# Transposed projection of the compressed K/V branch, with block assembly straight from SBUF

A Trainium2 kernel in Tile, reviewed for correctness before it was run.

## The reference

~~~python
import math
import jax, jax.numpy as jnp
from jax import lax
import numpy as np
D_MODEL = 1024
BATCH = 1
SEQ = 256
DEPTH = 2
N_A_LAYERS = DEPTH // 2
N_B_LAYERS = DEPTH - N_A_LAYERS
D_FF = 2816
CONV_WIDTH = 3
N_HEADS = 16
N_KV_GROUPS = 4
HEADS_PER_GROUP = N_HEADS // N_KV_GROUPS
HEAD_DIM = D_MODEL // N_HEADS
N_BRANCH = 3
CMP_BLOCK = 32
CMP_STRIDE = 16
CMP_HIDDEN = 2 * HEAD_DIM
SLC_BLOCK = 64
N_SELECT = 16
WINDOW = 512
Q_BLOCK = 128
N_BUCKETS = 32
MAX_EXACT = N_BUCKETS // 2
MAX_DISTANCE = 4096
EPS = 1e-6
NEG = -1e30
BIG = 1e30
kernel_name = "yoco_shortconv_nsa_macaron"
def rmsnorm(x, g):
    xf = x.astype(jnp.float32)
    y = xf * lax.rsqrt(jnp.mean(xf * xf, axis=-1, keepdims=True) + EPS)
    return (y * g.astype(jnp.float32)).astype(x.dtype)
def swiglu_ffn(x, w_in, w_out):
    gate, up = jnp.split(x @ w_in, 2, axis=-1)
    return (jax.nn.silu(gate) * up) @ w_out
def rel_bucket(rel):
    n = jnp.maximum(rel, 0)
    nf = jnp.maximum(n, 1).astype(jnp.float32)
    large = MAX_EXACT + (jnp.log(nf / MAX_EXACT) / math.log(MAX_DISTANCE / MAX_EXACT)
                         * (N_BUCKETS - MAX_EXACT)).astype(jnp.int32)
    large = jnp.minimum(large, N_BUCKETS - 1)
    return jnp.where(n < MAX_EXACT, n, large)
def short_conv_mixer(x, w_in, conv_w, w_out):
    b_gate, c_gate, v = jnp.split(x @ w_in, 3, axis=-1)
    u = c_gate * v
    y = lax.conv_general_dilated(u, conv_w[:, None, :], window_strides=(1,),
                                 padding=[(CONV_WIDTH - 1, 0)],
                                 dimension_numbers=('NWC', 'WIO', 'NWC'),
                                 feature_group_count=D_MODEL)
    return (b_gate * y) @ w_out
def compress(raw, pe, w1, w2):
    bsz, s = raw.shape[0], raw.shape[1]
    nc = (s - CMP_BLOCK) // CMP_STRIDE + 1
    idx = jnp.arange(nc)[:, None] * CMP_STRIDE + jnp.arange(CMP_BLOCK)[None, :]
    blk = raw[:, idx] + pe[None, None, :, None, :]
    blk = blk.transpose(0, 3, 1, 2, 4).reshape(bsz, N_KV_GROUPS, nc, CMP_BLOCK * HEAD_DIM)
    return jax.nn.gelu(blk @ w1) @ w2
def shared_kv(h, kv_norm, w_kv, k_norm, pe_k, pe_v, w1_k, w2_k, w1_v, w2_v):
    bsz, s, _ = h.shape
    kv = (rmsnorm(h, kv_norm) @ w_kv).reshape(bsz, s, N_BRANCH, 2, N_KV_GROUPS, HEAD_DIM)
    k_c = rmsnorm(compress(kv[:, :, 0, 0], pe_k, w1_k, w2_k), k_norm[0])
    v_c = compress(kv[:, :, 0, 1], pe_v, w1_v, w2_v)
    ns = s // SLC_BLOCK
    k_s = rmsnorm(kv[:, :, 1, 0], k_norm[1]).transpose(0, 2, 1, 3).reshape(bsz, N_KV_GROUPS, ns, SLC_BLOCK, HEAD_DIM)
    v_s = kv[:, :, 1, 1].transpose(0, 2, 1, 3).reshape(bsz, N_KV_GROUPS, ns, SLC_BLOCK, HEAD_DIM)
    pad = ((0, 0), (0, 0), (WINDOW, 0), (0, 0))
    k_w = jnp.pad(rmsnorm(kv[:, :, 2, 0], k_norm[2]).transpose(0, 2, 1, 3), pad)
    v_w = jnp.pad(kv[:, :, 2, 1].transpose(0, 2, 1, 3), pad)
    return k_c, v_c, k_s, v_s, k_w, v_w
def masked_softmax(s, mask):
    return jax.nn.softmax(jnp.where(mask, s.astype(jnp.float32), NEG), axis=-1)
def nsa_mixer(x, w_q, q_norm, w_o, rel_bias, kv):
    k_c, v_c, k_s, v_s, k_w, v_w = kv
    bsz, s, _ = x.shape
    G, HG, dh = N_KV_GROUPS, HEADS_PER_GROUP, HEAD_DIM
    proj = x @ w_q
    q = rmsnorm(proj[..., :N_HEADS * dh].reshape(bsz, s, G, HG, dh), q_norm)
    q = q.transpose(0, 2, 3, 1, 4)
    gates = jax.nn.sigmoid(proj[..., N_HEADS * dh:].astype(jnp.float32))
    gates = gates.reshape(bsz, s, G, HG, N_BRANCH).transpose(0, 2, 3, 1, 4).astype(x.dtype)
    nc, ns = k_c.shape[2], k_s.shape[2]
    n_sel = min(N_SELECT, ns)
    scale = HEAD_DIM ** -0.5
    c_start = jnp.arange(nc) * CMP_STRIDE
    c_end = c_start + CMP_BLOCK - 1
    s_start = jnp.arange(ns) * SLC_BLOCK
    overlap = (jnp.clip(jnp.minimum(c_start[:, None] + CMP_BLOCK, s_start[None, :] + SLC_BLOCK)
                        - jnp.maximum(c_start[:, None], s_start[None, :]), 0) / CMP_STRIDE).astype(jnp.float32)
    bias_grp = rel_bias.reshape(N_BUCKETS, G, HG).transpose(1, 0, 2)
    bi = jnp.arange(bsz)[:, None, None, None]
    gi = jnp.arange(G)[None, :, None, None]
    blk_ids = jnp.arange(ns)
    def head_bias(rel):
        return rel_bias[rel_bucket(rel)].reshape(rel.shape + (G, HG)).transpose(2, 3, 0, 1)
    def block(qb):
        q0 = qb * Q_BLOCK
        qblk = lax.dynamic_slice_in_dim(q, q0, Q_BLOCK, axis=3)
        gblk = lax.dynamic_slice_in_dim(gates, q0, Q_BLOCK, axis=3)
        t = q0 + jnp.arange(Q_BLOCK)
        rel_c = t[:, None] - c_end[None, :]
        s_c = jnp.einsum('bghqd,bgnd->bghqn', qblk, k_c) * scale + head_bias(rel_c)
        p_c = masked_softmax(s_c, rel_c >= 0)
        p_c = jnp.where((t >= CMP_BLOCK - 1)[:, None], p_c, 0.0)
        o_c = jnp.einsum('bghqn,bgnd->bghqd', p_c.astype(v_c.dtype), v_c)
        imp = jnp.einsum('bghqn,nj->bgqj', p_c, overlap)
        blk_t = t // SLC_BLOCK
        valid = blk_ids[None, :] <= blk_t[:, None]
        forced = ((blk_ids[None, :] == 0) | (blk_ids[None, :] == blk_t[:, None])
                  | (blk_ids[None, :] == blk_t[:, None] - 1))
        score = jnp.where(valid, jnp.where(forced, BIG, imp), NEG)
        _, idx = lax.top_k(score, n_sel)
        k_sel = k_s[bi, gi, idx].reshape(bsz, G, Q_BLOCK, n_sel * SLC_BLOCK, dh)
        v_sel = v_s[bi, gi, idx].reshape(bsz, G, Q_BLOCK, n_sel * SLC_BLOCK, dh)
        pos = (idx[..., None] * SLC_BLOCK + jnp.arange(SLC_BLOCK)).reshape(bsz, G, Q_BLOCK, n_sel * SLC_BLOCK)
        rel_s = t[None, None, :, None] - pos
        bias_s = bias_grp[gi, rel_bucket(rel_s)].transpose(0, 1, 4, 2, 3)
        s_s = jnp.einsum('bghqd,bgqkd->bghqk', qblk, k_sel) * scale + bias_s
        p_s = masked_softmax(s_s, (rel_s >= 0)[:, :, None])
        o_s = jnp.einsum('bghqk,bgqkd->bghqd', p_s.astype(v_sel.dtype), v_sel)
        k_wb = lax.dynamic_slice_in_dim(k_w, q0, Q_BLOCK + WINDOW, axis=2)
        v_wb = lax.dynamic_slice_in_dim(v_w, q0, Q_BLOCK + WINDOW, axis=2)
        s_pos = q0 - WINDOW + jnp.arange(Q_BLOCK + WINDOW)
        rel_w = t[:, None] - s_pos[None, :]
        mask_w = (rel_w >= 0) & (rel_w < WINDOW) & (s_pos >= 0)[None, :]
        s_w = jnp.einsum('bghqd,bgkd->bghqk', qblk, k_wb) * scale + head_bias(rel_w)
        p_w = masked_softmax(s_w, mask_w)
        o_w = jnp.einsum('bghqk,bgkd->bghqd', p_w.astype(v_wb.dtype), v_wb)
        return gblk[..., 0:1] * o_c + gblk[..., 1:2] * o_s + gblk[..., 2:3] * o_w
    out = lax.map(block, jnp.arange(s // Q_BLOCK))
    out = out.transpose(1, 0, 4, 2, 3, 5).reshape(bsz, s, N_HEADS * dh)
    return out @ w_o
def setup_inputs(seed: int = 0) -> dict:
    key = jax.random.key(seed)
    ks = jax.random.split(key, 32)
    def w(k, shape, fan_in):
        return jax.random.normal(k, shape, jnp.float32) * (fan_in ** -0.5)
    def gain(k, shape):
        return 1.0 + 0.02 * jax.random.normal(k, shape, jnp.float32)
    q_cols = N_HEADS * HEAD_DIM + N_BRANCH * N_HEADS
    kv_cols = N_BRANCH * 2 * N_KV_GROUPS * HEAD_DIM
    return {
        'x': jax.random.normal(ks[0], (BATCH, SEQ, D_MODEL), jnp.float32),
        'ffn1_norm': gain(ks[1], (DEPTH, D_MODEL)),
        'ffn1_w_in': w(ks[2], (DEPTH, D_MODEL, 2 * D_FF), D_MODEL),
        'ffn1_w_out': w(ks[3], (DEPTH, D_FF, D_MODEL), D_FF),
        'mix_norm': gain(ks[4], (DEPTH, D_MODEL)),
        'ffn2_norm': gain(ks[5], (DEPTH, D_MODEL)),
        'ffn2_w_in': w(ks[6], (DEPTH, D_MODEL, 2 * D_FF), D_MODEL),
        'ffn2_w_out': w(ks[7], (DEPTH, D_FF, D_MODEL), D_FF),
        'conv_w_in': w(ks[8], (N_A_LAYERS, D_MODEL, 3 * D_MODEL), D_MODEL),
        'conv_w': w(ks[9], (N_A_LAYERS, CONV_WIDTH, D_MODEL), CONV_WIDTH),
        'conv_w_out': w(ks[10], (N_A_LAYERS, D_MODEL, D_MODEL), D_MODEL),
        'attn_w_q': w(ks[11], (N_B_LAYERS, D_MODEL, q_cols), D_MODEL),
        'attn_q_norm': gain(ks[12], (N_B_LAYERS, HEAD_DIM)),
        'attn_w_o': w(ks[13], (N_B_LAYERS, N_HEADS * HEAD_DIM, D_MODEL), N_HEADS * HEAD_DIM),
        'kv_norm': gain(ks[14], (D_MODEL,)),
        'w_kv': w(ks[15], (D_MODEL, kv_cols), D_MODEL),
        'k_norm': gain(ks[16], (N_BRANCH, HEAD_DIM)),
        'cmp_pe_k': 0.1 * jax.random.normal(ks[17], (CMP_BLOCK, HEAD_DIM), jnp.float32),
        'cmp_pe_v': 0.1 * jax.random.normal(ks[18], (CMP_BLOCK, HEAD_DIM), jnp.float32),
        'cmp_w1_k': w(ks[19], (CMP_BLOCK * HEAD_DIM, CMP_HIDDEN), CMP_BLOCK * HEAD_DIM),
        'cmp_w2_k': w(ks[20], (CMP_HIDDEN, HEAD_DIM), CMP_HIDDEN),
        'cmp_w1_v': w(ks[21], (CMP_BLOCK * HEAD_DIM, CMP_HIDDEN), CMP_BLOCK * HEAD_DIM),
        'cmp_w2_v': w(ks[22], (CMP_HIDDEN, HEAD_DIM), CMP_HIDDEN),
        'rel_bias': 0.5 * jax.random.normal(ks[23], (N_BUCKETS, N_HEADS), jnp.float32),
    }
def reference(x, ffn1_norm, ffn1_w_in, ffn1_w_out, mix_norm, ffn2_norm, ffn2_w_in, ffn2_w_out,
              conv_w_in, conv_w, conv_w_out, attn_w_q, attn_q_norm, attn_w_o,
              kv_norm, w_kv, k_norm, cmp_pe_k, cmp_pe_v, cmp_w1_k, cmp_w2_k, cmp_w1_v, cmp_w2_v,
              rel_bias):
    h = x
    kv = None
    for i in range(DEPTH):
        if i == N_A_LAYERS:
            kv = shared_kv(h, kv_norm, w_kv, k_norm, cmp_pe_k, cmp_pe_v,
                           cmp_w1_k, cmp_w2_k, cmp_w1_v, cmp_w2_v)
        h = h + 0.5 * swiglu_ffn(rmsnorm(h, ffn1_norm[i]), ffn1_w_in[i], ffn1_w_out[i])
        hn = rmsnorm(h, mix_norm[i])
        if i < N_A_LAYERS:
            h = h + short_conv_mixer(hn, conv_w_in[i], conv_w[i], conv_w_out[i])
        else:
            j = i - N_A_LAYERS
            h = h + nsa_mixer(hn, attn_w_q[j], attn_q_norm[j], attn_w_o[j], rel_bias, kv)
        h = h + 0.5 * swiglu_ffn(rmsnorm(h, ffn2_norm[i]), ffn2_w_in[i], ffn2_w_out[i])
    return h
_drawn_inputs = setup_inputs
def setup_inputs(seed=0):
    import zlib
    import numpy as np
    out = dict(_drawn_inputs(seed))
    spreads = {}
    factors = {'ffn1_norm': 4.085,
     'ffn2_norm': 6.673,
     'attn_q_norm': 8.0,
     'kv_norm': 8.0,
     'k_norm': 8.0,
     'cmp_pe_k': 8.0,
     'cmp_pe_v': 24.432}
    for name, (base, spread) in spreads.items():
        noise = np.random.default_rng([zlib.crc32(name.encode()), seed]).standard_normal(out[name].shape)
        drawn = base * np.exp(spread * noise) if base else spread * noise
        out[name] = __import__('jax').numpy.asarray(drawn.astype(out[name].dtype))
    for name, factor in factors.items():
        out[name] = (out[name] * factor).astype(out[name].dtype)
    return out
~~~

## The kernel before

This version passed the check below.

Parts that the change does not touch are left out, as marked.

~~~python
import math
import numpy as np
import concourse.bass as bass
import concourse.tile as tile
from concourse import mybir
from concourse._compat import with_exitstack
F32 = mybir.dt.float32
F32R = mybir.dt.float32r
I32 = mybir.dt.int32
AF = mybir.ActivationFunctionType
ALU = mybir.AluOpType
AX = mybir.AxisListType
P = 128
T = 256
D = 1024
FF = 2816
NF = FF // P
ND = D // P
EPS = 1e-6
NEG = -1e30
NB = 32
OHW = 512
G_FFN1, G_MIX, G_FFN2, G_KV, G_CONV, G_Q, G_K = 0, 16, 32, 48, 56, 80, 81
S_PE, S_W2, S_ID, S_CM, S_N = 0, 32, 160, 288, 289
G_N = 84
KW = 768
NWARM = 8
GROUPS = ((0,), (1,), (2,), (3,), (4, 5), (6, 7))
EARLY = (4, 5)
SQUARES = ((1,), (3,))
NBUF = 6
CHUNK = 2048
ORDER = """
SQ_0_0 SQ_0_1 GT GC RD_0_0 GA RD_0_1 PW_0 F F NW_0 F F WA_0 QM_0_0 F QM_0_1 QT_0 WD_0 QC_0 F GX S_0 F M_0_0 F WA_1
E_0_0 M_0_1 SQ_1_0 F F SQ_1_1 WD_1 E_0_1 S_1 RD_1_0 RD_1_1 M_1_1 GE PW_1 NW_1 WA_2 E_1_1 R_0_0 F F F QM_1_0 QM_1_1 GD
F M_1_0 QT_1 QC_1 E_1_0 CM_0 N_0_0 CX_0 F F SQ_2_0 SQ_2_1 R_1_1 R_0_1 N_1_1 WD_2 N_0_1 S_2 F T_0_0 RD_2_0 WA_3 RD_2_1
M_2_0 PW_2 F F M_2_1 CE_0 WA_4 F E_2_1 CR_0 F R_1_0 C_0_0_d T_1_1 F F E_2_0 C_1_1_d T_0_1 H_0 CG_0 NW_2 F C_0_1_d WA_5
S_3 R_2_0 QM_2_0 N_1_0 T_1_0 QM_2_1 SQ_3_0 N_2_0 SQ_3_1 RD_3_0 RD_3_1 CH_0 M_3_0 M_3_1 CI_0 PW_3 NW_3 QT_2 C_1_0 R_2_1
QC_2 CL_0 CM_1 E_3_1 H_1 T_2_0 N_2_1 S_4 C_2_0 CH_1_d E_3_0 CP_0 R_3_1 M_4_1 T_2_1 C_2_1 M_4_0 R_3_0 QM_3_0 CX_1
QM_3_1 H_2 S_5 CE_1 N_3_1 CPC_0_d E_4_0 CR_1 T_3_1 C_3_1 CH_2_d WA_6 QT_3 QC_3 N_3_0 CG_1 V_0 T_3_0 H_3 R_4_0 O_0 CI_1
M_5_1 M_5_0 S_6 CH_3_d E_4_1 P_0 V_1 E_5_0 CL_1 N_4_0 T_4_0 CM_2 M_6_1 CX_2 C_3_0_d CE_2 R_4_1 CR_2 CP_1 CPC_1_d
C_4_0_d N_4_1 V_3 R_5_0 E_5_1 T_4_1 N_5_0 H_4 M_6_0 O_1 CH_4_d CG_2 S_7 E_6_0 C_4_1 CI_2 E_6_1 P_1 V_2 CL_2 R_5_1
M_7_1 O_2 R_6_0 CP_2 O_3 N_6_0 N_5_1_d CPC_2_d P_2 V_4 O_4 T_6_0 T_5_0 T_5_1 P_3 WD_3 P_4 R_6_1 E_7_1 WO_0_a H_5
C_5_1_d CH_5 M_7_0 CM_3 N_6_1 C_5_0_d WO_1_a T_6_1 CX_3 R_7_1 H_6 CE_3 V_5 C_6_0 E_7_0 WD_4 N_7_1_d T_7_1 CR_3 CG_3
WA_7 WO_2_a C_6_1_d R_7_0 N_7_0_d WD_5 T_7_0 CI_3 WO_3_a C_7_0 WD_6 O_5 CL_3 CH_6 C_7_1 CP_3 CPC_3 V_6 H_7 P_5 WA_8
O_6 WD_7 CH_7 P_6 V_7 WO_0_b O_7 WD_8 WO_1_b P_7 WO_3_b WA_9 WO_0_c WO_1_c WO_2_b WO_2_c WO_3_c WD_9
"""
@with_exitstack
def trunk(ctx, tc, A, out):
    nc = tc.nc
    ve, ac, pe, po, sy = nc.vector, nc.scalar, nc.tensor, nc.gpsimd, nc.sync
    cp = ctx.enter_context(tc.tile_pool(name="cp", bufs=1))
    sb = ctx.enter_context(tc.tile_pool(name="sb", bufs=1))
    ps = ctx.enter_context(tc.tile_pool(name="ps", bufs=1, space=bass.MemoryType.PSUM))
    dr = ctx.enter_context(tc.tile_pool(name="dr", bufs=1, space=bass.MemoryType.DRAM))
    ctx.enter_context(tc.manual_schedule())
    uid = [0]
    def mk(shape, tag, bufs, dt=F32, pool=None):
        uid[0] += 1
        return (pool or sb).tile(list(shape), dt, tag=tag, name=f"{tag}_{uid[0]}", bufs=bufs)
    def one(shape, name, dt=F32):
        return cp.tile(list(shape), dt, tag=name, name=name)
    def bank(shape=(P, 512)):
        return mk(shape, "a", 4, pool=ps)
    def bank2():
        return mk([P, 2, 512], "mm", 2, pool=ps)
    def act(shape=(P, 512), dt=F32R):
        return mk(shape, "act", 22, dt)
    def t2(shape=(P, 512), dt=F32):
        return mk(shape, "t2", 7, dt)
# ... lines 71 to 74 left out
    class Halves:
        def __init__(self):
            self.t = [act(), act()]
        def __getitem__(self, at):
            c = at[1]
            return self.t[c.start // 512][at[0], c.start % 512:c.start % 512 + c.stop - c.start]
    class Stream:
        def __init__(self):
            self.src, self.where, self.units = [], [], []
            self.loaded = self.at = self.freed = 0
            self.stage = {}
            self.half = []
            self.spare, self.gone = set(), 0
            self.limit, self.cap = NBUF, 1 << 20
        def add(self, src, lo=0, hi=None, joint=0):
            hi = src.shape[1] if hi is None else hi
            while lo < hi:
                n = min(CHUNK, hi - lo)
                for u in range(max(n // 1024, 1)):
                    self.where.append((len(self.src), u, joint))
                self.src.append(src[:, lo:lo + n])
                lo += n
        def load(self, c):
            while self.loaded <= min(c, len(self.src) - 1):
                st = mk([P, CHUNK], "ws", 3)
                src = self.src[self.loaded]
                sy.dma_start(st[:, :src.shape[1]], src)
                self.stage[self.loaded] = st
                self.loaded += 1
        def room(self):
            i = len(self.units) + len(self.half)
            if i >= min(len(self.where), self.cap):
                return False
            return i in self.spare or i - sum(s < i for s in self.spare) < self.freed + self.limit
        def high(self):
            if not self.room():
                return
            i = len(self.units) + len(self.half)
            c, u, joint = self.where[i]
            self.load(c)
            src = self.stage[c][:, u * 1024:min((u + 1) * 1024, self.src[c].shape[1])]
            if joint:
                parts = []
                n = src.shape[1] // joint
                for x, tag in enumerate(("wh", "wl")[:-(-n // 4) if joint == P else 1]):
                    k = 4 if joint == P else n
                    t = mk([P, k, 2, joint], tag, NBUF, F32R)
                    v = src[:, x * k * joint:(x + 1) * k * joint].rearrange("p (k m) -> p k m", k=k)
                    ac.copy(t[:, :, 0], v)
                    parts.append((v, t))
                self.half.append(parts)
            elif i in self.spare:
                h = Halves()
                for x in range(2):
                    ac.copy(h.t[x], src[:, x * 512:(x + 1) * 512])
                self.half.append((src, h))
            else:
                h = mk([P, 1024], "wh", NBUF, F32R)
                ac.copy(h, src)
                self.half.append((src, h))
            if i + 1 < len(self.where) and self.where[i + 1][0] != c:
                self.load(c + 2)
        def low(self):
            if not self.half:
                return
            half = self.half.pop(0)
            if isinstance(half, list):
                for v, t in half:
                    ve.tensor_tensor(out=t[:, :, 1], in0=v, in1=t[:, :, 0].bitcast(F32), op=ALU.subtract)
                self.units.append(tuple(t for _, t in half))
                return
            src, h = half
            if isinstance(h, Halves):
                l = Halves()
                for x in range(2):
                    ve.tensor_tensor(out=l.t[x], in0=src[:, x * 512:(x + 1) * 512], in1=h.t[x].bitcast(F32), op=ALU.subtract)
                self.units.append((h, l))
                return
            l = mk([P, 1024], "wl", NBUF, F32R)
            ve.tensor_tensor(out=l, in0=src, in1=h.bitcast(F32), op=ALU.subtract)
            self.units.append((h, l))
        def pump(self, n=NBUF):
            while n > 0 and (self.half or self.room()):
                if not self.half:
                    self.high()
                self.low()
# ... lines 161 to 172 left out
    W = Stream()
# ... lines 174 to 222 left out
    row_d = dr.tile([16, OHW], F32, tag="row", name="row_d")
# ... lines 224 to 237 left out
    class Norm:
# ... lines 239 to 253 left out
        def squares(self, c):
# ... lines 255 to 260 left out
            if c == ND - 1:
                self.parts = t2([P, 2, T], F32R)
                po.tensor_copy(out=self.parts[:, 0], in_=self.sq)
                po.tensor_tensor(out=self.parts[:, 1], in0=self.sq, in1=self.parts[:, 0].bitcast(F32), op=ALU.subtract)
        def rows(self):
            pb = bank()
            for x in range(2):
# ... lines 268 to 272 left out
            return r
        def cols(self):
            pb = bank()
            for tt in range(2):
# ... lines 277 to 282 left out
    turn = [0]
    def half(o, u, x, q, rhs, start, stop):
        pe.matmul(o if x == 0 else o[:, :T], u[x][:, q * P:(q + 1) * P], rhs if x == 0 else rhs[:, :T], start=start, stop=stop, skip_group_check=True)
    def a_pass(todo, last=7):
# ... lines 287 to 291 left out
        turn[0] = ways[1]
    def split(src, dst):
        ac.copy(dst[:, :T], src)
        ve.tensor_tensor(out=dst[:, T:], in0=src, in1=dst[:, :T].bitcast(F32), op=ALU.subtract)
# ... lines 296 to 307 left out
    def ffn_evac(r, R, hid):
# ... lines 309 to 316 left out
        hid.append(hd)
    def a_group(parts, xs, late=False, mid=None, fresh=False):
        us = W.take(len(parts))
        if fresh:
# ... lines 321 to 352 left out
    def out_evac(o, c, factor, norm, prep=True):
# ... lines 354 to 357 left out
        norm.tile(c)
# ... lines 359 to 362 left out
    def out_proj(lhs, factor, norm, final=False):
# ... lines 364 to 391 left out
        if final:
# ... lines 393 to 403 left out
            norm.tile(c + 1)
# ... lines 405 to 410 left out
    def first_tiles():
        o = [bank2(), bank2()]
        w = [[mk([P, 2, 4, P], t, NBUF, F32R) for t in ("wh", "wl")] for _ in range(4)]
        for g in GROUPS:
            ks = slice(g[0] % 4, g[-1] % 4 + 1)
            wt = [w[2 * f + g[0] // 4] for f in range(2)]
            def high(f, copy):
                copy(out=wt[f][0][:, :, ks], in_=parts[f, g])
            def low(f):
# ... lines 420 to 430 left out
            for k in g:
                nm.tile(k, False)
# ... lines 433 to 453 left out
    def first_rms(o):
# ... lines 455 to 461 left out
        for k in range(8):
            z = slice(k % 4 * 32, k % 4 * 32 + 32)
            pe.matmul(pb[z, :T], ones[:, :32], sq[k // 2][:, k % 2], start=(k < 4), stop=(k >= 4))
        s = t1()
        ac.copy(s, pb[:, :T])
        W.high()
        run(1, 0, range(4))
# ... lines 469 to 474 left out
        s = t1()
        ac.activation(s, pc[:, :T], AF.Sqrt, scale=1.0 / (32 * D), bias=epst)
        r = mk([P, T], "R", 2)
        ve.reciprocal(r, s)
# ... lines 479 to 485 left out
    def conv_evac(f, ocv, ob, R, R2, zs):
# ... lines 487 to 492 left out
        b = t1()
        ac.copy(b, ob[:, T:])
        ve.tensor_tensor(out=b, in0=ob[:, :T], in1=b, op=ALU.add)
        po.tensor_tensor(out=b, in0=b, in1=R, op=ALU.mult)
        yield
        tap = [gt[:, G_CONV + 8 * a + f:G_CONV + 8 * a + f + 1] for a in range(3)]
        y = t1()
        ac.activation(y, u[:, 2:], AF.Copy, scale=tap[2])
        ve.scalar_tensor_tensor(out=y, in0=u[:, 1:T + 1], scalar=tap[1], in1=y, op0=ALU.mult, op1=ALU.add)
        ve.scalar_tensor_tensor(out=y, in0=u[:, 0:T], scalar=tap[0], in1=y, op0=ALU.mult, op1=ALU.add)
        yield
        ve.tensor_tensor(out=y, in0=y, in1=b, op=ALU.mult)
        z = act()
        split(y, z)
        zs.append(z)
    zs = []
    box = [None]
    def conv_mid():
        R = nm.rows()
# ... lines 512 to 514 left out
    for f in range(8):
        ob, ocv = bank(), bank2()
        a_group([ocv[:, 0], ocv[:, 1], ob], xs, mid=conv_mid if f == 0 else None, fresh=f < 2)
        weave(conv_evac(f, ocv, ob, *box[0], zs), 1 if f == 7 else 3)
    xs = new_xs()
# ... lines 520 to 526 left out
    def load_bias(j):
        pp, hg = divmod(j, 4)
        b = kt8[:, j, T:].rearrange("p (a n) -> p a n", a=2)
        src = bass.AP(tensor=row_d.tensor, offset=row_d.offset + (8 * pp + hg) * OHW,
                      ap=[[1, P], [4 * OHW, 2], [1, 256]])
        sy.dma_start(b, src)
        bias[j] = b
    def c_bias(j):
# ... lines 535 to 544 left out
    xk_a = mk([P, 4, 512], "kt", 1, F32R)
    xkv = [xk_a[:, k] for k in range(4)] + [t2(dt=F32R) for _ in range(4)]
    nm = Norm([(xkv, G_KV), (xs, G_FFN1 + 8)])
    out_proj(hid, 0.5, nm)
    del hid
    def b_full(xk, mid=None, shadow=None, o=None):
        o = o or [bank(), bank()]
        for k in range(8):
            if k % 2 == 0:
# ... lines 554 to 562 left out
            if k % 2 == 1:
                W.done()
            if shadow is not None:
                shadow(k)
        return o
    def scaled(o, rc):
        r = []
        for tt in range(2):
            kn = t2()
            ac.activation(kn, o[tt], AF.Copy, scale=rc[:, tt:tt + 1])
            r.append(kn)
        return r
    def squares(kns):
        s = sm([P, 16])
        for tt, kn in enumerate(kns):
            sq = t2()
            po.tensor_tensor(out=sq, in0=kn, in1=kn, op=ALU.mult)
            ve.tensor_reduce(out=s[:, tt * 8:tt * 8 + 8], in_=sq.rearrange("p (n d) -> p n d", d=64), axis=AX.X, op=ALU.add)
        return s
    def inv_rms(s):
        n = s.shape[0]
        s2 = sm([P, 16])[:n, :s.shape[1]]
        ac.activation(s2, s, AF.Sqrt, scale=1.0 / 64, bias=epst[:n])
        s3 = sm([P, 16])[:n, :s.shape[1]]
        ve.reciprocal(s3, s2)
        return s3
    KC = (16, 272)
    V = [one([P, 512], f"V{tt}") for tt in range(2)]
    vc = one([P, 2, 2, 64], "vc", F32R)
    zero = t2()
    po.memset(zero, 0.0)
    po.tensor_copy(out=vc.rearrange("p a b c -> p (a b c)"), in_=zero[:, :256])
    kv = {}
    def kv_mid():
        kv["rc"] = nm.cols()
    ok = b_full(xkv, kv_mid)
    rc = kv["rc"]
    kns = scaled(ok, rc)
    ov = b_full(xkv)
    for tt in range(2):
        ac.activation(V[tt], ov[tt], AF.Copy, scale=rc[:, tt:tt + 1])
    W.limit = 5
    oc = b_full(xkv)
    R1 = nm.rows()
    cn = [[act([P, 4, 2, 64], F32) for _ in range(2)] for _ in range(2)]
    for tt in range(2):
        for x in range(2):
            src = oc[tt][:, x * 256:(x + 1) * 256].rearrange("p (a d) -> p a d", d=64)
            ac.activation(cn[tt][x], src[:, :, None, :].to_broadcast([P, 4, 2, 64]), AF.Copy, scale=rc[:, tt:tt + 1])
    KT = mk([P, 2, 528], "kt", 1)
    raw = [mk([P, 16, 64], t, NBUF) for t in ("wh", "wl")]
    for r in raw:
        po.memset(r.rearrange("p i m -> p (i m)"), 0.0)
    peT = small[:, S_PE:S_PE + 32].rearrange("p (a i) -> p a i", a=2)
    def k_trans(tt):
        pb = bank()
        for q in range(4):
            pe.transpose(pb[:, q * P:(q + 1) * P], kns[tt][:, q * P:(q + 1) * P], ident)
        for b in range(2):
            c0 = KC[b] + tt * P
            ac.activation(KT[:, :, c0:c0 + P], pb[:, b * 256:(b + 1) * 256].rearrange("p (g t) -> p g t", g=2), AF.Copy,
                          scale=gt[:, G_K + 1 + b:G_K + 2 + b])
    def c_trans(tt, x):
        pb = bank([P, 4, P])
        for g in range(4):
            pe.transpose(pb[:, g], cn[tt][x][:, g].rearrange("p a d -> p (a d)"), ident)
        for hf in range(2):
            rows = slice(hf * 64, (hf + 1) * 64)
            n0 = 8 * tt - hf
            lo, hi = max(n0, 0), min(n0 + 8, 15)
            s0, nn = (lo - n0) * 16, hi - lo
            ve.tensor_tensor(
                out=raw[x][rows].rearrange("p i (g n) -> p g n i", g=4)[:, :, lo:hi],
                in0=pb[rows, :, s0:s0 + nn * 16].rearrange("p g (n i) -> p g n i", i=16),
                in1=peT[rows, x][:, None, None, :].to_broadcast([64, 4, nn, 16]), op=ALU.add)
    def rh_split(x):
        rh = []
        for q in range(4):
            r = act([P, 4, 2, 64])
            ac.copy(r[:, :, 0], raw[x][:, q * 4:q * 4 + 4])
            po.tensor_tensor(out=r[:, :, 1], in0=raw[x][:, q * 4:q * 4 + 4], in1=r[:, :, 0].bitcast(F32), op=ALU.subtract)
            rh.append(r)
        return rh
    both, both48 = one([P, 64], "both"), one([96, 48], "both48")
    def c_hidden(rh):
        ph = bank()
        us = W.take(2)
        for i in range(16):
            w = us[i // 8][i % 8 // 4][:, i % 4]
            pe.matmul(ph[:, :256], rh[i // 4][:, i % 4].rearrange("p a m -> p (a m)"), w.rearrange("p a m -> p (a m)"),
                      start=(i == 0), stop=(i == 15))
        a = t1()
        ac.copy(a, ph[:, :256])
        W.done(2)
        return a
    def c_total(a):
        ph = bank()
        for x in range(2):
            pe.matmul(ph[:, :64], a[:, x * P:(x + 1) * P], both, start=(x == 0), stop=(x == 1))
        r = t1([P, 64])
        ac.copy(r, ph[:, :64])
        gelu(r)
        return r
    def gelu(a):
        b = t1([P, 64])
        po.tensor_tensor(out=b, in0=a, in1=a, op=ALU.mult)
        po.tensor_scalar(out=b, in0=b, scalar1=0.044715, scalar2=1.0, op0=ALU.mult, op1=ALU.add)
        po.tensor_tensor(out=b, in0=b, in1=a, op=ALU.mult)
        ac.activation(b, b, AF.Tanh, scale=math.sqrt(2.0 / math.pi))
        po.tensor_scalar(out=b, in0=b, scalar1=0.5, scalar2=0.5, op0=ALU.mult, op1=ALU.add)
        po.tensor_tensor(out=a, in0=a, in1=b, op=ALU.mult)
    w2 = [small[:, S_W2 + 64 * x:S_W2 + 64 * (x + 1)] for x in range(2)]
    def c_second(a, x):
        pc = bank()
        for g in range(4):
            pe.matmul(pc[:16, g * 64:(g + 1) * 64], a[:, g * 16:(g + 1) * 16], w2[x], start=True, stop=True)
        return pc
    def c_values(a):
        pc = bank([P, 2, 64])
        t = t1([P, 2, 64])
        a4 = t1([P, 4, 4, 16])
        po.tensor_copy(out=a4, in_=a.rearrange("p (g n) -> p g n", g=4)[:, :, None, :].to_broadcast([P, 4, 4, 16]))
        for g in range(4):
            z = slice(g % 2 * 64, g % 2 * 64 + 64)
            pe.matmul(pc[z, g // 2], a4[:, g].rearrange("p x n -> p (x n)"), w2[1], start=True, stop=True)
        for g2 in range(2):
            hi, lo = slice(g2 * 64, g2 * 64 + 32), slice(g2 * 64 + 32, g2 * 64 + 64)
            ac.copy(vc[hi, :, g2], pc[hi])
            ac.copy(t[lo].bitcast(F32R), pc[lo])
            ve.tensor_tensor(out=vc[lo, :, g2], in0=pc[lo], in1=t[lo], op=ALU.subtract)
    def kc_norm(pc):
        kc = t1()
        ac.copy(kc[:16], pc[:16, :256])
        sq = t1()
        po.tensor_tensor(out=sq[:16], in0=kc[:16], in1=kc[:16], op=ALU.mult)
        s = sm([P, 16])
        ve.tensor_reduce(out=s[:16, :4], in_=sq[:16].rearrange("p (n d) -> p n d", d=64), axis=AX.X, op=ALU.add)
        r = inv_rms(s[:16, :4])
        ve.tensor_tensor(out=kc[:16].rearrange("p (n d) -> p n d", d=64), in0=kc[:16].rearrange("p (n d) -> p n d", d=64),
                         in1=r[:, :, None].to_broadcast([16, 4, 64]), op=ALU.mult)
        return kc
    def kc_trans(kc):
        pk = bank()
        for g in range(2):
            pe.transpose(pk[:, g * 16:(g + 1) * 16], kc[:16, g * P:(g + 1) * P], ident[:16, :16])
        ac.activation(KT[:, :, :16], pk[:, :32].rearrange("p (g n) -> p g n", g=2), AF.Copy, scale=gt[:, G_K:G_K + 1])
    def bg(f):
        if f == 0:
            kv["s"] = squares(kns)
        elif f == 1:
            r = inv_rms(kv["s"])
            for tt in range(2):
                v = kns[tt].rearrange("p (n d) -> p n d", d=64)
                po.tensor_tensor(out=v, in0=v, in1=r[:, tt * 8:tt * 8 + 8, None].to_broadcast([P, 8, 64]), op=ALU.mult)
        elif f in (2, 3, 4, 5):
            c_trans((f - 2) % 2, (f - 2) // 2)
        elif f in (6, 7):
            k_trans(f - 6)
        elif f == 8:
            po.tensor_tensor(out=both, in0=ident[:, :64], in1=ident[:, 64:], op=ALU.add)
            po.tensor_tensor(out=both48, in0=ident[:96, :48], in1=ident[:96, 48:96], op=ALU.add)
        elif f == 9:
            kv["rk"] = rh_split(0)
        elif f == W1AT[0]:
            kv["ak"] = c_hidden(kv["rk"])
        elif f == 12:
            kv["ak"] = c_total(kv["ak"])
            kv["rv"] = rh_split(1)
            W.limit = NBUF
        elif f == W1AT[1]:
            kv["av"] = c_hidden(kv["rv"])
            kv["kc"] = kc_norm(c_second(kv["ak"], 0))
        elif f == 15:
            kv["av"] = c_total(kv["av"])
        elif f == 16:
            kc_trans(kv["kc"])
        elif f == 17:
            c_values(kv["av"])
    hid = ffn_in(xs, None, R1, bg)
    xs = new_xs()
    nm = Norm([(xs, G_MIX + 8)])
    out_proj(hid, 0.5, nm)
    del hid
    G = one([P, 2, 48], "G")
    cs = [one([P, 8, 4, 16], f"cs{x}", F32R) for x in range(2)]
    for x in range(2):
        po.memset(cs[x].bitcast(F32).rearrange("p a b c -> p (a b c)"), 0.0)
    ac.preload_act_table_set("natural_log_exp_and_others")
    W.cap = W.at + 9
    qt, ct, oT, wo, wo_banks, X = {}, {}, [], [], [], {}
    def q_mid():
        pb = bank()
        for tt in range(2):
            pe.matmul(pb[:, tt:tt + 1], nm.sq[:, tt * P:(tt + 1) * P], ones[:, :1], start=True, stop=True)
        X["e"] = s = sm([P, 12])
        ve.tensor_scalar(out=s[:, 8:10], in0=pb[:, :2], scalar1=1.0 / D, scalar2=EPS, op0=ALU.mult, op1=ALU.add)
        ve.tensor_scalar(out=s[:, 10:], in0=s[:, 8:10], scalar1=64 * EPS, scalar2=None, op0=ALU.mult)
    def q_square(q, tt):
        X["sq", q, tt] = sq = t2([P, T])
        ac.activation(sq, X["o", q][tt], AF.Square)
    def q_reduce(q, tt):
        s = X["e"] if q == 0 else X.setdefault(("s", q), sm([P, 8])) if tt == 0 else X["s", q]
        ve.tensor_reduce(out=s[:, tt * 4:tt * 4 + 4], in_=X.pop(("sq", q, tt)).rearrange("p (n d) -> p n d", d=64), axis=AX.X, op=ALU.add)
        if tt:
            z = s[:, :8].rearrange("p (a n) -> p a n", a=2)
            ve.tensor_tensor(out=z, in0=z, in1=X["e"][:, 10:, None].to_broadcast([P, 2, 4]), op=ALU.add)
    def q_power(q):
        x = X["e"][:, :10] if q == 0 else X["s", q]
        X["y", q] = y = sm([P, 10])[:, :10 if q == 0 else 8]
        ac.activation(y, x, AF.Ln)
        ac.activation(y, y, AF.Exp, scale=-0.5)
    def q_newton(q):
        x = X["e"][:, :10] if q == 0 else X.pop(("s", q))
# ... lines 776 to 781 left out
    def q_normed(q, tt):
        X["q", q, tt] = t = t2([P, T])
        r = X["r", q][:, tt * 4:tt * 4 + 4].rearrange("p (g a) -> p g a", g=2)[:, :, :, None].to_broadcast([P, 2, 2, 64])
        ve.tensor_tensor(out=t.rearrange("p (a g d) -> p g a d", g=2, d=64),
                         in0=X["o", q][tt].rearrange("p (g a d) -> p g a d", g=2, d=64), in1=r, op=ALU.mult)
        if tt:
            del X["o", q]
    def q_trans(g):
        X["qt", g] = pb = bank([P, 2, T])
        for a in range(2):
            for tt in range(2):
                pe.transpose(pb[:, a, tt * P:(tt + 1) * P], X["q", g, tt][:, a * P:a * P + P], ident)
    def q_gain(g):
        q = act([P, 2, T], F32)
        ac.activation(q, X.pop(("qt", g)), AF.Copy, scale=gq)
        for a in range(2):
            qt[2 * g + a] = q[:, a]
# ... lines 799 to 816 left out
    def later_queries():
        for q in (1, 2, 3):
            ob, us = bank([P, 2, T]), W.take(2)
            o = [ob[:, x] for x in range(2)]
            for tt in range(2):
# ... lines 822 to 829 left out
    def g_sum():
        X["og"] = og = bank()
        (u,), = W.take()
        for k in range(8):
            pe.matmul(og[:96], u[:, k].rearrange("p a m -> p (a m)"), xs[k], start=(k == 0), stop=(k == 7))
        W.done(1, False)
    def g_copy():
        X["gs"] = t1()[:96]
        ac.copy(out=X["gs"], in_=X["og"][:96, T:])
    def g_total():
        ve.tensor_tensor(out=X["gs"], in0=X.pop("og")[:96, :T], in1=X["gs"], op=ALU.add)
    def g_trans():
        X["pg"] = pg = bank()
        for tt in range(2):
            pe.matmul(pg[:, tt * 48:(tt + 1) * 48], X["gs"][:, tt * P:(tt + 1) * P], both48, start=True, stop=True)
        X["nrc"] = sm([P, 2])
        po.tensor_scalar(out=X["nrc"], in0=X["r", 0][:, 8:10], scalar1=-1.0, scalar2=None, op0=ALU.mult)
    def g_exp():
        for tt in range(2):
            ac.activation(G[:, tt], X["pg"][:, tt * 48:(tt + 1) * 48], AF.Exp, scale=X["nrc"][:, tt:tt + 1])
        del X["pg"]
    def g_out():
# ... lines 852 to 854 left out
    SC = ((16, 144), (160, 288), (304, 560), (560, 816))
    REG = [(0, 128), (128, 128), (256, 256), (512, 256)]
# ... lines 857 to 887 left out
    def normed(j, g2, eng):
# ... lines 889 to 892 left out
        for n, (c0, w) in enumerate(REG):
            if eng is po:
                eng.tensor_tensor(out=pr[:, c0:c0 + w], in0=pr[:, c0:c0 + w], in1=su[:, 4 + n:5 + n].to_broadcast([P, w]), op=ALU.mult)
            else:
                eng.tensor_scalar(out=pr[:, c0:c0 + w], in0=pr[:, c0:c0 + w], scalar1=su[:, 4 + n:5 + n], scalar2=None, op0=ALU.mult)
    def trans(j, g2):
        X["t", j, g2] = pb = bank([P, 2, T])
        for n, c0 in enumerate((0, 256, 128, 512)):
            pe.transpose(pb[:, n // 2, n % 2 * P:(n % 2 + 1) * P], X["pr", j, g2][:, c0:c0 + P], ident)
    def trans_hi(j):
        X["t", j] = pb = bank([P, 2, 2, P])
        for g2 in range(2):
            for b, c0 in enumerate((384, 640)):
                pe.transpose(pb[:, g2, b], X["pr", j, g2][:, c0:c0 + P], ident)
            del X["pr", j, g2]
    def copied(key, t, eng):
        eng(out=t, in_=X.pop(key))
        X["p", *key[1:]] = t
    def values(j):
        pp, o = j // 4, bank([P, T])
        lo, hi = [X.pop(("p", j, g2)) for g2 in range(2)], X.pop(("p", j))
        for b in range(2):
            for g2 in range(2):
                rows, c0 = slice(g2 * 64, g2 * 64 + 64), b * 256 + (2 * pp + g2) * 64
                pe.matmul(o[rows], V[0][:, c0:c0 + 64], lo[g2][:, b], start=(b == 0), stop=False)
        for b in range(2):
            for g2 in range(2):
                rows, c0 = slice(g2 * 64, g2 * 64 + 64), b * 256 + (2 * pp + g2) * 64
                pe.matmul(o[rows, P:], V[1][:, c0:c0 + 64], hi[:, g2, b], start=False, stop=False)
        pe.matmul(o, vc[:, pp].rearrange("p g d -> p (g d)"), ct.pop(j), start=False, stop=True)
        X["v", j] = o
    def out_hi(j):
        oT.append(act())
        ac.copy(oT[j][:, :T], X["v", j])
    def out_lo(j):
        ve.tensor_tensor(out=oT[j][:, T:], in0=X.pop(("v", j)), in1=oT[j][:, :T].bitcast(F32), op=ALU.subtract)
    def c_min(i):
        X["cm", i] = mc = sm([P, 8])
        ve.tensor_reduce(out=mc, in_=X["cb", i].rearrange("p a t g n -> p (a t g) n"), axis=AX.X, op=ALU.min)
    def c_less(i):
        X["cx", i] = cx = t1([P, 8, 16])
        po.tensor_tensor(out=cx, in0=X.pop(("cb", i)).rearrange("p a t g n -> p (a t g) n"),
                         in1=X.pop(("cm", i))[:, :, None].to_broadcast([P, 8, 16]), op=ALU.subtract)
    def c_exp(i):
        c = X["cx", i].rearrange("p a n -> p (a n)")
        ac.activation(c, c, AF.Exp, scale=-1.0)
    def c_recip(i):
        X["cr", i] = sc = sm([P, 8])
        ve.tensor_reduce(out=sc, in_=X["cx", i], axis=AX.X, op=ALU.add)
        ve.reciprocal(sc, sc)
    def c_gate(i):
# ... lines 944 to 947 left out
        po.tensor_tensor(out=v, in0=v, in1=g, op=ALU.mult)
        po.tensor_tensor(out=cx, in0=cx, in1=sc[:, :, None].to_broadcast([P, 8, 16]), op=ALU.mult)
    def c_high(i):
        ac.copy(cs[i % 2][:, :, 0:3:2], X["cx", i][:, :, None, :].to_broadcast([P, 8, 2, 16]))
    def c_low(i):
        c = cs[i % 2]
        po.tensor_tensor(out=c[:, :, 1].bitcast(F32), in0=X.pop(("cx", i)), in1=c[:, :, 0].bitcast(F32), op=ALU.subtract)
    def c_trans(i):
        X["ct", i] = pb = bank([P, 2, T])
        c = cs[i % 2].bitcast(F32).rearrange("p (a g) x n -> p a (g x n)", g=2)
        for n in range(4):
            pe.transpose(pb[:, n // 2, n % 2 * P:(n % 2 + 1) * P], c[:, n], ident)
    def c_copy(i, eng):
        r = act([P, 2, T])
        eng(out=r, in_=X.pop(("ct", i)))
        for a in range(2):
            ct[2 * i + a] = r[:, a]
    WO = {"a": range(5), "b": (5, 6), "c": [7]}
    def wo_part(c, part):
        if part == "a":
            if c % 2 == 0:
                wo_banks.append(bank2())
            wo.append((wo_banks[-1][:, c % 2], W.take()[0]))
        a_pass([(wo[c][0], wo[c][1], oT, WO[part])])
    copy = {"": ac.copy, "d": ve.tensor_copy}
    lq = later_queries()
    ops = {
# ... lines 975 to 977 left out
        "N": lambda j, g, e="": normed(j, g, ve if e else po), "T": trans, "H": trans_hi,
        "C": lambda j, g, e="": copied(("t", j, g), mk([P, 2, T], "xs", 8), copy[e]),
        "CH": lambda j, e="": copied(("t", j), act([P, 2, 2, P], F32), copy[e]),
        "V": values, "O": out_hi, "P": out_lo,
        "CM": c_min, "CX": c_less, "CE": c_exp, "CR": c_recip, "CG": c_gate, "CI": c_high, "CL": c_low, "CP": c_trans,
        "CPC": lambda i, e="": c_copy(i, copy[e]),
        "WA": lambda u: W.high(), "WD": lambda u: W.low(), "WO": wo_part,
    }
# ... lines 986 to 994 left out
    for c in range(ND):
        if c < 4:
            o = wo[c][0]
        else:
            o, (u,) = bank(), W.take()
            a_pass([(o, u, oT, range(8))])
            W.done(1, False)
        for x in range(2):
            ve.tensor_tensor(out=h[c], in0=o[:, x * T:(x + 1) * T], in1=h[c], op=ALU.add)
        nm.high(c)
        if c:
            nm.low(c - 1)
        if 0 < c < 2:
            W.low()
        if c < 1:
            W.high()
        nm.squares(c)
    nm.low(ND - 1)
    W.pump()
    del oT
    hid = ffn_in(xs, nm)
    class Store:
        def tile(self, c):
            sy.dma_start(out[c], h[c])
    out_proj(hid, 0.5, Store(), True)
def _rows(w):
    k, m = w.shape[0] // 128, w.shape[1] // 128
    return w.reshape(k, 128, m, 128).transpose(1, 2, 0, 3).reshape(128, -1)
def _layout(i):
    a = {n: np.asarray(v) for n, v in i.items()}
    x = a["x"][0].T.reshape(8, 128, 256).transpose(1, 0, 2)
    r = {}
    for n in ("ffn1", "ffn2"):
        w = a[n + "_w_in"]
        r[n + "_w_in"] = w.reshape(2, 8, 128, 2, NF, 128).transpose(0, 2, 4, 3, 1, 5).reshape(2, 128, -1)
        r[n + "_w_out"] = np.stack([_rows(w) for w in a[n + "_w_out"]])
    w = r["ffn1_w_in"][0][:, :4096].reshape(128, 2, 2, 8, 128).transpose(0, 3, 1, 2, 4).reshape(128, 8, 512)
    rows = np.concatenate([x, w], 2).reshape(128, -1)
    w = a["conv_w_in"][0].reshape(8, 128, 3, 8, 128)
    r["conv_w_in"] = np.concatenate([w[:, :, 1:], w[:, :, :1]], 2).transpose(1, 3, 2, 0, 4).reshape(128, -1)
    r["conv_w_out"] = _rows(a["conv_w_out"][0])
    w = a["w_kv"].reshape(8, 128, 3, 2, 256)
    parts = [w[:, :, 1:, 0], w[:, :, 1:, 1], w[:, :, 0]]
    r["w_kv"] = np.concatenate([p.reshape(8, 128, 512).transpose(1, 0, 2).reshape(128, -1) for p in parts], 1)
    for n in ("cmp_w1_k", "cmp_w1_v"):
        r[n] = a[n].reshape(2, 16, 64, 128).transpose(0, 2, 1, 3).reshape(128, -1)
    w = a["attn_w_q"][0]
    q = w[:, :1024].reshape(8, 128, 2, 2, 2, 128).transpose(2, 4, 1, 0, 3, 5).reshape(4, 128, -1)
    gates = w[:, 1024:].reshape(1024, 16, 3)
    gates = np.concatenate([gates[:, :, 1:2], gates[:, :, 0:1], gates[:, :, 2:3]], 2).reshape(1024, 48)
    r["attn_w_q"] = np.concatenate(list(q), 1)
    r["attn_w_g"] = gates.reshape(8, 128, 48).transpose(1, 0, 2).reshape(128, -1)
    r["attn_w_o"] = a["attn_w_o"][0].reshape(2, 2, 4, 64, 8, 128).transpose(1, 3, 4, 0, 2, 5).reshape(128, -1)
    r["rel_bias"] = a["rel_bias"]
    cols = [a[n].reshape(-1, 128).T for n in ("ffn1_norm", "mix_norm", "ffn2_norm", "kv_norm", "conv_w")]
    cols += [np.concatenate([a[n].reshape(-1, 64)] * 2, 1).T for n in ("attn_q_norm", "k_norm")]
    r["first"] = np.concatenate(cols + [rows], 1)
    cols = [a[n].reshape(2, 16, 64).transpose(0, 2, 1).reshape(128, 16) for n in ("cmp_pe_k", "cmp_pe_v")]
    cols += [a["cmp_w2_k"], a["cmp_w2_v"], np.eye(128, dtype=np.float32)]
    cols += [(np.arange(128) >= 31).astype(np.float32)[:, None]]
    r["small"] = np.concatenate(cols, 1)
    lim = [16, 23, 32, 46, 64, 91, 128, 182]
    oh = np.zeros((NB + 1, OHW), np.float32)
    for c in range(OHW):
        d = c - 127
        oh[NB if d < 0 else d if d < 16 else 15 + sum(d >= x for x in lim), c] = 1.0
    r["onehot"] = oh
    return r
def kernel(**inputs):
    import concourse.bacc as _bacc
    import concourse.tile as _tile
    from concourse import mybir as _mybir
    from concourse.bass_utils import run_bass_kernel_spmd as _run
    nc = _bacc.Bacc("TRN2", target_bir_lowering=False, num_devices=1, dynamic_dma_scratch_size=512)
    arrays, args = {}, {}
    for name, a in _layout(inputs).items():
        a = np.ascontiguousarray(a)
        arrays[f"in_{name}_dram"] = a
        args[name] = nc.dram_tensor(f"in_{name}_dram", a.shape, _mybir.dt.from_np(a.dtype), kind="ExternalInput").ap()
    res = nc.dram_tensor("out_0_dram", (8, 128, 256), _mybir.dt.from_np(np.dtype("float32")), kind="ExternalOutput").ap()
    with _tile.TileContext(nc) as tc:
        trunk(tc, args, res)
    r = _run(nc, [arrays], core_ids=[0])
    return np.ascontiguousarray(r.results[0]["out_0_dram"].reshape(D, T).T)[None]
~~~

## The change

The compressed K and V columns are now projected with the weights stationary, so the features come out on partitions and the tokens on the free axis. This removes the sixteen PE transposes and the duplicated copies that used to build the compression blocks. Each 128-column slice is summed from its high and low products, scaled by the row-broadcast inverse RMS, and added to the position embedding on its way into `raw`. The host layout reorders the last part of `w_kv` by output slice and adds a half-swapped copy of the embeddings, so that both vector operands start on the same partition.

~~~diff
--- before.py
+++ after.py
@@ -20,9 +20,9 @@
 NEG = -1e30
 NB = 32
 OHW = 512
 G_FFN1, G_MIX, G_FFN2, G_KV, G_CONV, G_Q, G_K = 0, 16, 32, 48, 56, 80, 81
-S_PE, S_W2, S_ID, S_CM, S_N = 0, 32, 160, 288, 289
+S_PE, S_W2, S_ID, S_CM, S_N = 0, 64, 192, 320, 321
 G_N = 84
 KW = 768
 NWARM = 8
 GROUPS = ((0,), (1,), (2,), (3,), (4, 5), (6, 7))
@@ -601,41 +601,42 @@
     ov = b_full(xkv)
     for tt in range(2):
         ac.activation(V[tt], ov[tt], AF.Copy, scale=rc[:, tt:tt + 1])
     W.limit = 5
-    oc = b_full(xkv)
+    oc = []
+    for n in range(4):
+        oc.append(bank())
+        a_group([oc[n]], xkv)
     R1 = nm.rows()
-    cn = [[act([P, 4, 2, 64], F32) for _ in range(2)] for _ in range(2)]
-    for tt in range(2):
-        for x in range(2):
-            src = oc[tt][:, x * 256:(x + 1) * 256].rearrange("p (a d) -> p a d", d=64)
-            ac.activation(cn[tt][x], src[:, :, None, :].to_broadcast([P, 4, 2, 64]), AF.Copy, scale=rc[:, tt:tt + 1])
+    cn = []
+    for n in range(4):
+        r = act([P, 2, T], F32)[:, 0]
+        ac.copy(r, oc[n][:, T:])
+        ve.tensor_tensor(out=r, in0=oc[n][:, :T], in1=r, op=ALU.add)
+        ve.tensor_tensor(out=r, in0=r, in1=R1, op=ALU.mult)
+        cn.append(r)
     KT = mk([P, 2, 528], "kt", 1)
     raw = [mk([P, 16, 64], t, NBUF) for t in ("wh", "wl")]
     for r in raw:
         po.memset(r.rearrange("p i m -> p (i m)"), 0.0)
-    peT = small[:, S_PE:S_PE + 32].rearrange("p (a i) -> p a i", a=2)
+    peT = small[:, S_PE:S_PE + 64].rearrange("p (s a i) -> p s a i", s=2, a=2)
     def k_trans(tt):
         pb = bank()
         for q in range(4):
             pe.transpose(pb[:, q * P:(q + 1) * P], kns[tt][:, q * P:(q + 1) * P], ident)
         for b in range(2):
             c0 = KC[b] + tt * P
             ac.activation(KT[:, :, c0:c0 + P], pb[:, b * 256:(b + 1) * 256].rearrange("p (g t) -> p g t", g=2), AF.Copy,
                           scale=gt[:, G_K + 1 + b:G_K + 2 + b])
-    def c_trans(tt, x):
-        pb = bank([P, 4, P])
-        for g in range(4):
-            pe.transpose(pb[:, g], cn[tt][x][:, g].rearrange("p a d -> p (a d)"), ident)
+    def c_blocks(n):
+        x, g = n // 2, n % 2 * 2
         for hf in range(2):
-            rows = slice(hf * 64, (hf + 1) * 64)
-            n0 = 8 * tt - hf
-            lo, hi = max(n0, 0), min(n0 + 8, 15)
-            s0, nn = (lo - n0) * 16, hi - lo
-            ve.tensor_tensor(
-                out=raw[x][rows].rearrange("p i (g n) -> p g n i", g=4)[:, :, lo:hi],
-                in0=pb[rows, :, s0:s0 + nn * 16].rearrange("p g (n i) -> p g n i", i=16),
-                in1=peT[rows, x][:, None, None, :].to_broadcast([64, 4, nn, 16]), op=ALU.add)
+            for g2 in range(2):
+                rows = slice(g2 * 64, (g2 + 1) * 64)
+                ve.tensor_tensor(
+                    out=raw[x][hf * 64:(hf + 1) * 64].rearrange("p i (g n) -> p g n i", g=4)[:, g + g2, :15],
+                    in0=cn[n][rows, hf * 16:hf * 16 + 240].rearrange("p (n i) -> p n i", i=16),
+                    in1=peT[rows, hf != g2, x][:, None, :].to_broadcast([64, 15, 16]), op=ALU.add)
     def rh_split(x):
         rh = []
         for q in range(4):
             r = act([P, 4, 2, 64])
@@ -714,9 +715,9 @@
             for tt in range(2):
                 v = kns[tt].rearrange("p (n d) -> p n d", d=64)
                 po.tensor_tensor(out=v, in0=v, in1=r[:, tt * 8:tt * 8 + 8, None].to_broadcast([P, 8, 64]), op=ALU.mult)
         elif f in (2, 3, 4, 5):
-            c_trans((f - 2) % 2, (f - 2) // 2)
+            c_blocks(f - 2)
         elif f in (6, 7):
             k_trans(f - 6)
         elif f == 8:
             po.tensor_tensor(out=both, in0=ident[:, :64], in1=ident[:, 64:], op=ALU.add)
@@ -1033,10 +1034,10 @@
     w = a["conv_w_in"][0].reshape(8, 128, 3, 8, 128)
     r["conv_w_in"] = np.concatenate([w[:, :, 1:], w[:, :, :1]], 2).transpose(1, 3, 2, 0, 4).reshape(128, -1)
     r["conv_w_out"] = _rows(a["conv_w_out"][0])
     w = a["w_kv"].reshape(8, 128, 3, 2, 256)
-    parts = [w[:, :, 1:, 0], w[:, :, 1:, 1], w[:, :, 0]]
-    r["w_kv"] = np.concatenate([p.reshape(8, 128, 512).transpose(1, 0, 2).reshape(128, -1) for p in parts], 1)
+    parts = [p.reshape(8, 128, 512).transpose(1, 0, 2).reshape(128, -1) for p in (w[:, :, 1:, 0], w[:, :, 1:, 1])]
+    r["w_kv"] = np.concatenate(parts + [w[:, :, 0].reshape(8, 128, 4, 128).transpose(1, 2, 0, 3).reshape(128, -1)], 1)
     for n in ("cmp_w1_k", "cmp_w1_v"):
         r[n] = a[n].reshape(2, 16, 64, 128).transpose(0, 2, 1, 3).reshape(128, -1)
     w = a["attn_w_q"][0]
     q = w[:, :1024].reshape(8, 128, 2, 2, 2, 128).transpose(2, 4, 1, 0, 3, 5).reshape(4, 128, -1)
@@ -1048,9 +1049,9 @@
     r["rel_bias"] = a["rel_bias"]
     cols = [a[n].reshape(-1, 128).T for n in ("ffn1_norm", "mix_norm", "ffn2_norm", "kv_norm", "conv_w")]
     cols += [np.concatenate([a[n].reshape(-1, 64)] * 2, 1).T for n in ("attn_q_norm", "k_norm")]
     r["first"] = np.concatenate(cols + [rows], 1)
-    cols = [a[n].reshape(2, 16, 64).transpose(0, 2, 1).reshape(128, 16) for n in ("cmp_pe_k", "cmp_pe_v")]
+    cols = [a[n].reshape(2, 16, 64)[half].transpose(0, 2, 1).reshape(128, 16) for half in ([0, 1], [1, 0]) for n in ("cmp_pe_k", "cmp_pe_v")]
     cols += [a["cmp_w2_k"], a["cmp_w2_v"], np.eye(128, dtype=np.float32)]
     cols += [(np.arange(128) >= 31).astype(np.float32)[:, None]]
     r["small"] = np.concatenate(cols, 1)
     lim = [16, 23, 32, 46, 64, 91, 128, 182]
~~~

## The check

The check is the build for the chip, then a run in the instruction-level simulator with its race detector on. The run must end, and the outputs must be finite and agree with the reference within bounds. The ways it can end:

A. it passes
B. a data race: two accesses to the same memory (SBUF, PSUM or DRAM) that nothing orders, a PSUM bank conflict among them
C. a semaphore race: a wait that different increments can meet, or an increment or clear that is not ordered with a wait and can change what the wait sees
D. deadlock or hang: instructions wait on each other for ever, whether the build finds the cycle, the simulator stops, or the run times out
E. NaN or inf turns up in an output or on the way
F. wrong values: finite, but they differ from the reference by more than the check allows
G. a read of memory that was never written or still holds another tile's data, or an access out of bounds
H. the build refuses the kernel: no space, an operand or instruction that the hardware rules do not allow, or a check of the builder such as low-precision accumulation
I. the chip stops the program with an error

## The review, before the run

**Weight layout: safe.** `w[:, :, 0].reshape(8, 128, 4, 128).transpose(1, 2, 0, 3)` gives four units of 8×128 = 1024 columns. Each holds all eight k blocks of one slice, which is what `u[x][:, q * P:(q + 1) * P]` in `half` expects. The old `b_full` also used four units. `W.limit = 5` still leaves one `wh` and one `wl` slot for `raw`.

**Arithmetic: safe.** `half` puts high×[hi|lo] over 512 columns and low×hi over `[:, :T]`, so `oc[:, :T] + oc[:, T:]` is the full product. `R1` is per token and broadcast over partitions, so it replaces the old `rc` scale.

**Block indices: safe.** Slice n has x = n//2 and groups n%2·2 + g2, with feature d on partition g2·64+d. The read `hf * 16:hf * 16 + 240` gives token 16(n+hf)+i for 15 blocks. The highest token is 255.

**Embedding: safe.** Copy s=0 has half g2 on rows g2·64, and s=1 is swapped. `hf != g2` therefore picks half hf. Both inputs start at g2·64, so the different-quadrant input hazard on the Vector engine does not arise. Only the output moves to hf·64. The bool index should act as 0 or 1.

**Offsets and space.** `S_W2` 64, `S_ID` 192, `S_CM` 320 and `S_N` 321 agree with the concatenation. `small` grows by 128 bytes per partition. `cn` still takes four `act` slots. Block 15 of `raw` stays zero from the memset, as before.

**PSUM slots: the place of least trust.** `bank()` uses tag `"a"` with 4 buffers. Before the change, `oc` held two of them and `nm.rows()` took a third. Now `oc.append(bank())` runs four times with no evacuation inside the loop, so `oc[0..3]` hold all four slots.

The next statement is `R1 = nm.rows()`, which opens with `pb = bank()`. That is a fifth tile, and its first write is a PE matmul. No `oc` bank is released until both of its readers have run: `ac.copy(r, oc[n][:, T:])` and `ve.tensor_tensor(out=r, in0=oc[n][:, :T], ...)`. Both are written after `rows()`.

By engine, in code order:
- PE runs the four `oc` groups, then the `pb` matmul, which waits for `oc[0]` to be released.
- `rows()` must read `pb` from PSUM, which only ACT or VE can do. By analogy with `first_rms`, this is an ACT Sqrt followed by a VE reciprocal into `R`. These wait for the PE matmul.
- `ac.copy` and the VE add on `oc[0]` stand behind those reads in the same queues.

Releasing `oc[0]` needs both ACT and VE, so the cycle closes whichever engine reads `pb` first. The banks of `ok`, `ov` and `nm.cols()` have their readers earlier, but their slots are the ones `oc` has taken over. The `"mm"` banks are a different tag.

The way out would be a scheduler that lifts the `oc[0]` copy and add above the blocked `rows()` work. Neither needs `R1`. However, the kernel runs under `tc.manual_schedule()`, and its `ORDER` string and `weave` generators indicate that the written order per engine is kept.

The old `ORDER` does have five `"a"` banks open in written order at `T_5_1` (`V_3`, `V_4`, `T_6_0`, `T_5_0`, `T_5_1`). There the releasing `P_3` is VE work with nothing blocked ahead of it, so per-engine order still progresses. That escape is absent here.

**Races and NaN.** Tile orders the remaining accesses. Each `cn` tile is fully written over its 256 columns before `c_blocks` reads it.

Chances: A 27%, B 1%, C 1%, D 62%, E 1%, F 2%, G 1%, H 4%, I 1%.

Forecast: D.

## The result

The version deadlocked.

~~~text
DeadlockException: Deadlock detected!
Tile ws_827_4907 (needed by I-4908, InstDMACopy from kernel.py::101) is waiting for a slot of tag 'ws' of pool 'sb' (bufs=3); all of that tag's slots are held by ws_794_4710, ws_799_4744, ws_821_4894.
Tile a_805_4818 (needed by I-4819, InstMatmult from kernel.py::268) is waiting for a slot of tag 'a' of pool 'ps' (bufs=4); all of that tag's slots are held by a_801_4750, a_802_4767, a_803_4784, a_804_4801.
If the tiles on a line above must be live at the same time, raise bufs= for their tag or give some of them another tag.
  line 1076, in kernel: with _tile.TileContext(nc) as tc:
~~~

## The repair

A later version passed the same check. Against the failing version:

~~~diff
--- before.py
+++ after.py
@@ -596,30 +596,30 @@
     def kv_mid():
         kv["rc"] = nm.cols()
     ok = b_full(xkv, kv_mid)
     rc = kv["rc"]
     kns = scaled(ok, rc)
     ov = b_full(xkv)
     for tt in range(2):
         ac.activation(V[tt], ov[tt], AF.Copy, scale=rc[:, tt:tt + 1])
     W.limit = 5
-    oc = []
-    for n in range(4):
-        oc.append(bank())
-        a_group([oc[n]], xkv)
-    R1 = nm.rows()
     cn = []
     for n in range(4):
+        o = bank()
+        a_group([o], xkv)
+        W.pump()
         r = act([P, 2, T], F32)[:, 0]
-        ac.copy(r, oc[n][:, T:])
-        ve.tensor_tensor(out=r, in0=oc[n][:, :T], in1=r, op=ALU.add)
+        ac.copy(r, o[:, T:])
+        ve.tensor_tensor(out=r, in0=o[:, :T], in1=r, op=ALU.add)
+        cn.append(r)
+    R1 = nm.rows()
+    for r in cn:
         ve.tensor_tensor(out=r, in0=r, in1=R1, op=ALU.mult)
-        cn.append(r)
     KT = mk([P, 2, 528], "kt", 1)
     raw = [mk([P, 16, 64], t, NBUF) for t in ("wh", "wl")]
     for r in raw:
         po.memset(r.rearrange("p i m -> p (i m)"), 0.0)
     peT = small[:, S_PE:S_PE + 64].rearrange("p (s a i) -> p s a i", s=2, a=2)
     def k_trans(tt):
         pb = bank()
         for q in range(4):
             pe.transpose(pb[:, q * P:(q + 1) * P], kns[tt][:, q * P:(q + 1) * P], ident)
~~~

## Why

**The fault.** The changed code opens four PSUM banks and reads none of them before it asks for a fifth:

`for n in range(4):` / `oc.append(bank())` / `a_group([oc[n]], xkv)` / `R1 = nm.rows()`

`bank()` is `mk(shape, "a", 4, pool=ps)`, so tag `a` has four slots. `rows()` begins with `pb = bank()`, the fifth.

**Code order, holders and waiter.**
1. The holders come first: `a_801_4750`, `a_802_4767`, `a_803_4784`, `a_804_4801`. Their `mk` counters are consecutive and their instruction numbers lie 17 apart. That fits a tile and sixteen matmuls (eight high, eight low) per trip, so these are `oc[0]` to `oc[3]`.
2. The waiter is next: `a_805_4818`, 17 further on, needed by a matmul at line 268. Line 268 is the first line inside the loop of `rows()`, so this tile is its `pb`.
3. The readers that would free `oc[0]` come after both: `ac.copy(r, oc[n][:, T:])` and the add on `oc[n][:, :T]`.

**Who waits for whom.** The matmul into `pb` needs a bank. A bank is free only after an ACT copy and a VE add. Under `tc.manual_schedule()`, read as keeping each engine's written order, those stand behind the reads of `pb` in `rows()`, which need the matmul. The copy and the add do not use `R1`, so it is their written place, not a need for `R1`, that closes the cycle. Before the change `oc` was two banks and `pb` a third, which fits in four.

**The `ws` line.** `ws_794_4710` and `ws_799_4744` were loaded before `a_801`. By the counters only one `mk` tile (800) was made between `ws_799` and `a_801`, and none from there up to `a_805`; `high` loads two chunks ahead with `self.load(c + 2)`. The chunks' splits (`ac.copy` in `high`, `ve.tensor_tensor` in `low`) therefore come after `rows()` in the code, on the same two engines. `ws_827_4907` comes later still and waits for those splits. This reads as a consequence of the stall, but no run isolates it.

**The repair.** The reordering breaks the `a` cycle. Each trip now takes `o = bank()`, runs its group and `W.pump()`, then does `ac.copy(r, o[:, T:])` and the add on `o[:, :T]`. When `rows()` asks for a bank, every holder's readers are ahead of its reads of `pb` in their queues and need nothing from `rows()`, so a bank can come free. `R1 = nm.rows()` follows the loop. The multiply by `R1` moves to `for r in cn:` and touches SBUF only. The cycle is truly removed, though `pb` may still wait for a bank: no check is relaxed and no slot added.

Moving `cn.append(r)` is bookkeeping. `W.pump()` places weight splits inside the loop. Breaking the `a` cycle does not need it. Whether the reordering alone would pass without it was not run.

The message's hint to raise `bufs=` does not fit here. Tag `a` takes 4 banks and `mm` takes 2 × 2 banks (`[P, 2, 512]` fp32 each). That is all eight banks per partition given by the Trainium skill, "PSUM — Partial Sum Buffer".

**Not settled.** Lines 269 to 272 are left out, so which of ACT or VE first reads `pb` is not visible. Because each `oc` bank needs both engines, the cycle closes either way.

## On a chip

No program reaches the chip, because the build stops. If the same queue orders and slot waits were emitted, TensorE and whichever of ScalarE and VectorE reads `pb` first would wait on each other for ever; the Trainium skill, "Debugging Trainium Hangs", lists an unsatisfiable set of dependencies or semaphore waits as a cause of kernel hangs. This rests on that page and on the code's order; nothing was run on a chip.

## The review in hindsight

The review was right, in letter and in cause. The deciding step was to count slots of tag `"a"` at the moment of `R1 = nm.rows()`: "`oc[0..3]` hold all four slots", then "a fifth tile, and its first write is a PE matmul". The tool's line on tag `a` names exactly these five tiles.

The second good step was not to stop at the count. It noted that the copy and the add do not need `R1`, so a free scheduler could have escaped. It then used `tc.manual_schedule()` and the in-order queues to close that way out. It also saw that a bank's release needs both ACT and VE, so it could not matter which of them reads `pb` first in the left-out lines of `rows()`.

One gap is real but small. For the weight stream it checked the layout, the number of units, and that `W.limit = 5` leaves slots for `raw`. It did not ask where the splits of the next chunks now stand. The loop over `a_group` makes no such splits, so they fall behind `rows()`, and the tool's other line, on tag `ws`, shows the staging slots held as well.

## What to carry to other kernels

When a change raises the number of accumulator tiles open at once, count the open tiles of that PSUM tag at every later `bank()` call, including those hidden inside helpers such as `rows()`. A tile counts as open until its last access, read or write, so check whether those accesses stand behind any work in their engines' written order that depends on the next request. Under a manual schedule, a reader that needs nothing from the blocked step can still deadlock if it is written, on its engine, behind work that waits for that step. Evacuate each bank in the trip that fills it, and leave the step that needs the later result to work from SBUF.
